# A change to a kernel

A Trainium2 kernel in raw Bass. Each change is traced through the code before it is run; then its result is given, and at the end why.

## The inputs

From the reference program:

~~~python
D_MODEL = 1024
BATCH = 1
SEQ = 256
DEPTH = 1
DEC_BATCH = 8
DEC_SEQ = 4
PAST_LEN = 2048
PAGE_SIZE = 128
D_MIX = D_MODEL
SSD_WIDTH = D_MIX // 2
SSD_HEAD_DIM = 64
SSD_HEADS = SSD_WIDTH // SSD_HEAD_DIM
SSD_GROUPS = 2
HEADS_PER_GROUP = SSD_HEADS // SSD_GROUPS
D_STATE = 128
CONV_W = 4
CONV_DIM = SSD_WIDTH + 2 * SSD_GROUPS * D_STATE
SSD_CHUNK = 128
MLP_WIDTH = D_MIX - SSD_WIDTH
MLP_HEADS = 8
MLP_HEAD_DIM = MLP_WIDTH // MLP_HEADS
MLP_CHUNK = 128
IN_DIM = SSD_WIDTH + CONV_DIM + SSD_HEADS + 2 * MLP_WIDTH
N_EXPERTS = 32
TOP_K = 4
D_FF = D_MODEL
SWIGLU_LIMIT = 7.0
SWIGLU_ALPHA = 1.702
MOE_BLOCK = 128
PLE_DIM = 256
EPS = 1e-6
kernel_name = "hymba_ssd_chunkmlp_moe_step"
~~~

The reference program's inputs, by name, type and shape:

~~~text
x_prompt: float32 [1, 256, 1024]
x_sample: float32 [8, 4, 1024]
state_ssm: float32 [1, 8, 8, 64, 128]
state_conv: float32 [1, 8, 3, 1024]
p_prompt: float32 [1, 1, 256, 256]
p_sample: float32 [1, 8, 4, 256]
norm_mix_g: float32 [1, 1024]
w_in: float32 [1, 1024, 2568]
conv_w: float32 [1, 4, 1024]
conv_b: float32 [1, 1024]
dt_bias: float32 [1, 8]
a_log: float32 [1, 8]
d_skip: float32 [1, 8]
ssd_norm_g: float32 [1, 512]
v_norm_g: float32 [1, 512]
v_norm_b: float32 [1, 512]
w_spatial: float32 [1, 8, 128, 128]
b_spatial: float32 [1, 8, 128]
mlp_out_g: float32 [1, 512]
w_out: float32 [1, 1024, 1024]
norm_moe_g: float32 [1, 1024]
w_router: float32 [1, 1024, 32]
b_router: float32 [1, 32]
w_up: float32 [1, 32, 1024, 2048]
b_up: float32 [1, 32, 2048]
w_down: float32 [1, 32, 1024, 1024]
b_down: float32 [1, 32, 1024]
norm_ple_g: float32 [1, 1024]
w_ple_gate: float32 [1, 1024, 1024]
w_ple_proj: float32 [1, 256, 1024]
norm_final_g: float32 [1024]
~~~

## The kernel

This version passes the check below. Parts that the changes do not touch are left out, as marked.

~~~python
from contextlib import ExitStack
import concourse.bass as bass
from concourse import mybir
ALU = mybir.AluOpType
ACT = mybir.ActivationFunctionType
AX_X = mybir.AxisListType.X
F32 = mybir.dt.float32
BF16 = mybir.dt.bfloat16
I32 = mybir.dt.int32
P = 128
D = 1024
KD = D // P
T_PROMPT, B_S, L_S = 256, 8, 4
T_S = B_S * L_S
T = T_PROMPT + T_S
ROWS = [128, 128, T_S]
TOK = [slice(0, 128), slice(128, 256), slice(256, T)]
NCH = 3
# ... lines 19 to 27 left out
LIMIT, ALPHA, EPS = 7.0, 1.702, 1e-6
NEG = -1e30
BIG = 3e38
def plan_psum():
    both = [(c, hf) for c in range(NCH) for hf in range(2)]
    jobs = [("gx", 1, None)]
    jobs += [(("xT", *ch), 1, None) for ch in both]
    jobs += [(("xbc", t), 2, b) for t, b in enumerate((7, 0, 1, 2))]
    jobs += [("rsb", 1, 3), ("dtT", 1, 4), ("par", 3, 5), ("dt", 3, 6), (("wT", 0), 1, 7), (("wT", 1), 1, 3), ("bT", 1, 0)]
    jobs += [("acum", 2, 4), ("acT", 1, 5), (("xbc", 4), 2, 6), ("acb2", 1, 2), ("decs", 1, 7)]
    jobs += [(("acb", q // GROUPS, q % GROUPS), 2, b) for q, b in enumerate((1, 3, 5, 0))]
    jobs += [(("xbc", t), 2, b) for t, b in ((5, 4), (6, 2), (7, 6))] + [("rep", 2, 1), (("z", 0), 1, 3)]
    jobs += [(("cv", 0), 1, 5), (("cv", 1), 1, 7)]
    jobs += [(("cb", c), 2, b) for c, b in enumerate((0, 4, 2))]
    jobs += [(("xtm", 0), 1, 6), (("btm", 0), 1, 1), (("xtm", 1), 1, 3), (("btm", 1), 1, 5), (("xtm", 2), 1, 7), (("btm", 2), 4, 0)]
    jobs += [("yos", 4, 6), (("z", 1), 1, 1)]
    jobs += [(("h0T", b), 1, (2, 3, 4, 5)) for b in range(B_S)]
    jobs += [(("st", c), 1, (7, 0)) for c in range(2)]
    jobs += [(("yd", 0), 1, 2), (("yd", 1), 1, 3), ("yo1", 1, 4), (("yd", 2), 1, 5)]
    jobs += [("zuv2", 3, 7)] + [(("ns", 0, t), 4, (2, 3, 4, 5)) for t in range(4)] + [(("v", 0), 1, 6)]
    jobs += [(("ns", 1, t), 4, (0, 1, 2, 3)) for t in range(4)] + [(("v", 1), 1, 7), ("hf", 1, 4)]
    jobs += [(("u", 0), 1, 5), (("u", 1), 1, 6)]
    few = (7, 6, 5)
    jobs += [(("cat", c, 0), 1, (2, 3, 4)) for c in ORDER] + [(("sp", n), 1, few) for n in (2, "a", "b")]
    jobs += [(("wo", 2), 4, 0)] + [(("wo", c, hf), 1, 1 + 2 * c + hf) for c in range(2) for hf in range(2)]
    jobs += [(("cat", c, 1), 1, few) for c in ORDER]
    jobs += [(("mT", 2, 0), 1, 5), (("mT", 2, 1), 1, 6), (("lgT", 2), 1, 7), (("lg", 2), 1, 0)]
    jobs += [(("mT", 0, 0), 1, 1), (("mT", 0, 1), 1, 2), (("lgT", 0), 1, 7), (("lg", 0), 1, 0), (("mT", 1, 0), 1, 5)]
# ... lines 56 to 62 stand in the diff
            place[name] = (list(full), list(free))
            continue
        if not isinstance(bank, int):
            banks = bank or tuple(range(8))
            turn[banks] = turn.get(banks, -1) + 1
            bank = banks[turn[banks] % len(banks)]
        place[name] = (bank, full[bank] + 1, free[bank], free[bank] + reads)
        full[bank] += 1
        free[bank] += reads
    return place
def build(nc, I, O):
    PS = plan_psum()
    ctx = ExitStack()
    with ctx:
# ... lines 77 to 81 left out
        h = sb("h", [P, NCH, D])
        aT = sb("aT", [P, KD, T])
# ... lines 84 to 113 left out
        ss_x, rs_x, ss_m, rs_m, ss_o, rs_o, ss_p, rs_p, ss_f, rs_f, rs_v, ss_f2 = (stat[:, n, :] for n in range(12))
# ... lines 115 to 162 left out
        rem = view(4608, NCH, D)
# ... lines 164 to 167 left out
        aT_flat = aT[:, :, :].rearrange("p k t -> p (k t)")
# ... lines 169 to 178 left out
        pp = view(17916, NCH, D)
        w_pp, prows, pT = view(17916, 2, D), view(19964, NCH, PLE), view(16844, 2, T)
# ... lines 181 to 185 left out
        pgs = view(10240, NCH, D)
        hn = view(4608, NCH, D)
        gfin = view(7680, D)
        yout = view(13312, NCH, D)
# ... lines 190 to 194 left out
        w_pg = ring[:, 0:8192].rearrange("p (k n) -> p k n", k=KD)
# ... lines 196 to 206 left out
        bank = [ctx.enter_context(nc.psum_tensor(f"bank{b}", [P, 512], F32)) for b in range(8)]
        bup_split = nc.dram_tensor("bup_split", [3, NE, 2 * FF + D], BF16, kind="Internal").ap()
        bank_full = [ctx.enter_context(nc.semaphore(f"bank_full{b}")) for b in range(8)]
        bank_free = [ctx.enter_context(nc.semaphore(f"bank_free{b}")) for b in range(8)]
        S = semaphores(
            "a_ok ach act_ready bias_in oh_ok oh_tab aex_ok anexp a0_free a0_full a1_free a1_full bmask_ok brow_in bs_in bup_in "
            "bup_parts bup_stored cmask_ok consts conv_ok cv_out dec_in dt_in sel8_ok dtabs dtadd dtexp dtln "
            "eac_ok fin_ss fss g_ok g_ready gex gf_in gl_ok g_in rdiag_ok rs_ok zuv_ok tap_ok nac_ok rsg_ok rsv_ok vz_ok pbr_in h0_in h0t_used hf_out hfin hss ident_ok idle_ok "
# ... lines 215 to 217 left out
            "gm_in pre_ok root_ok xact_ok xdtd_ok xt_full xt_ready y_full y_ok y_out ygs yn_ok yo_ok ysb_ok z_in")
# ... lines 219 to 233 left out
            b, _, _, after = PS[name]
            eng.wait_ge(bank_free[b], after)
        def scatter_reads(j):
            return sum(2 if SCATTER[m][0] == 2 else 1 for m in range(j % 2, j + 1, 2))
        def freed(name):
            return bank_free[PS[name][0]]
        PP, PP_BANK = [(2, None), (0, 0), (0, 1), (1, 0), (1, 1)], [3, 5, 6, 7, 0]
        PAIRS = BODY * MID // 2
# ... lines 242 to 248 stand in the diff
        hs3 = lambda ap: ap.rearrange("p (h d) -> p h d", d=HD)
        def over(ap, shape):
            return ap.unsqueeze(2).to_broadcast(shape)
        block = ctx.enter_context(nc.Block())
        @block.sync
        def _(sp):
            xr = I["x_prompt"].rearrange("a (c p) d -> p (a c) d", p=P)
# ... lines 256 to 371 left out
            for x in range(BODY):
                fetch(n_more * NE + BODY * last + x, BODY * last + x, x)
            sp.wait_ge(S["up_full"], n_pass * (2 * NE))
            wpg = I["w_ple_gate"][0].rearrange("(k p) n -> p k n", p=P)
            for q in range(2):
                sp.dma_start(w_pg[:, 4 * q:4 * q + 4, :], wpg[:, 4 * q:4 * q + 4, :]).then_inc(pw_in[q], 16)
            sp.wait_ge(S["h_ok"], 6)
            sp.dma_start(gfin, I["norm_final_g"].partition_broadcast(P)).then_inc(S["gf_in"], 16)
# ... lines 380 to 386 stand in the diff
                    else:
                        sp.dma_start(O["y_sample"].rearrange("b s d -> (b s) d")[:, half], yout[0:T_S, 2, half])\
                          .then_inc(S["y_out"], 16)
            sp.wait_ge(S["y_out"], 32 * NCH)
        @block.gpsimd
        def _(pool):
            n_done = [0]
            def step(ins):
                n_done[0] += 1
                ins.then_inc(S["pch"], 1)
                pool.wait_ge(S["pch"], n_done[0])
# ... lines 398 to 458 left out
            pool.dma_start(O["new_conv_prompt"][0, 0], cv[T_S - 3:T_S, :]).then_inc(S["cv_out"], 16)
            for t in range(1, L_S):
                at = 2 * T_S - B_S + B_S * t
                pool.dma_start(O["new_conv_sample"][0, :, t - 1, :], cv[at:at + B_S, :]).then_inc(S["cv_out"], 16)
# ... lines 463 to 465 left out
            pool.dma_start(O["new_ssm_sample"][0].rearrange("b h q n -> b (h q) n").rearrange("b (t p) n -> p b t n", p=P),
                           h0).then_inc(S["ns_out"], 16)
            stored(pool, "hf")
            pool.dma_start(O["new_ssm_prompt"][0, 0].rearrange("h q n -> (h q) n").rearrange("(t p) n -> p t n", p=P),
                           xdt[:, 0, :].rearrange("p (t n) -> p t n", t=4)).then_inc(S["hf_out"], 16)
            pool.wait_ge(S["vn_ok"], 3)
            pool.dma_start(O["new_chunk_v_sample"][0].rearrange("b s d -> (b s) d"), vs[0:T_S, 2, :])\
# ... lines 473 to 493 left out
            def row_rstd(n):
                c = ORDER[n]
                out, sums = rs_o[:, c:c + 1], ss_o[:, c:c + 1]
                v, t = nwt[:, 0, 0:1], nwt[:, 1, 0:1]
                pool.wait_ge(S["hss"], n + 1)
                step(pool.tensor_scalar(v, sums, 1.0 / D, EPS, ALU.mult, ALU.add))
# ... lines 500 to 519 left out
        def _(pe):
            def open_bank(name):
                b, _, before, _ = PS[name]
                if before:
                    pe.wait_ge(bank_free[b], before)
                return bank[b]
            def close_bank(name, mm):
                mm.then_inc(bank_full[PS[name][0]], 1)
# ... lines 528 to 534 left out
            o = open_bank("gx")
            for k in range(KD):
                mm = pe.transpose(o[:, k:k + 1], prow[0:1, k * P:(k + 1) * P], ident[0:1, 0:1])
            close_bank("gx", mm)
            def transposed(name, src, c, k0=0):
                o = open_bank(name)
# ... lines 541 to 544 left out
                close_bank(name, mm)
            def rows_product(tag, c, w, ks=range(KD), first=True, last=True, src=aT, halves=(0, 1), split=False):
                for hf in ((None,) if c == 2 else halves):
                    name = (tag, 2) if c == 2 else (tag, c, hf)
                    o = open_bank(name) if first else bank[PS[name][0]]
                    sums = 2 if split and c == 2 else 1
                    for k in ks:
                        start, stop = first and k - ks[0] < sums, last and ks[-1] - k < sums
                        for f in ((0, 1) if c == 2 else (hf,)):
                            at = T_S * (2 * (k % sums) + f)
                            out = o[at:at + T_S, :] if c == 2 else o[:, :]
                            mm = pe.matmul(out, src[:, k, TOK[c]], w[:, k, 512 * f:512 * f + 512], start=start, stop=stop)
                    if last:
                        close_bank(name, mm)
# ... lines 559 to 565 left out
            def cleared(name):
                o = open_bank(name)
                pe.matmul(o[:, :], idle_rows[:, 0:P], idle_rows[:, 0:512], start=True, stop=True)
                return o
            def project_xbc(ts, ks=range(KD)):
                for t in ts:
                    o = open_bank(("xbc", t)) if ks[0] == 0 else bank[PS[("xbc", t)][0]]
                    for k in ks:
                        pe.wait_ge(xbc_in[k // 2], 16)
                        mm = pe.matmul(o[:, 0:T], w_xbc[:, k, t * P:(t + 1) * P], aT[:, k, :],
                                       start=(k == 0), stop=(k == KD - 1))
                    if ks[-1] == KD - 1:
                        close_bank(("xbc", t), mm)
# ... lines 579 to 585 left out
            o = open_bank("rsb")
            for c in range(NCH):
                mm = pe.matmul(o[:, TOK[c]], ones[0:ROWS[c], :], rdiag[0:ROWS[c], c, 0:ROWS[c]], start=True, stop=True)
            close_bank("rsb", mm)
            pe.wait_ge(S["dt_in"], 16)
            o = cleared("dtT")
            for k in range(KD):
                at = T_S * (k % 4)
                mm = pe.matmul(o[at:at + HEADS, 0:T], w_dt[:, k, :], aT[:, k, :], start=(k < 4), stop=(k >= 4))
            close_bank("dtT", mm)
            pe.wait_ge(S["par_in"], 16 * 7)
            o = open_bank("par")
# ... lines 598 to 601 left out
            close_bank("par", mm)
# ... lines 603 to 605 left out
            o = open_bank("dt")
            for c in range(NCH):
                mm = pe.matmul(o[0:ROWS[c], 8 * c:8 * c + 8], dtT[:, TOK[c]], sel8, start=True, stop=True)
            close_bank("dt", mm)
            project_xbc((1, 2), range(4, 8))
            pe.wait_ge(S["wmask"], 1)
            for q in range(2):
                o = open_bank(("wT", q))
                for j in range(4):
                    mm = pe.transpose(o[:, j * P:(j + 1) * P], wsp[:, 4 * q + j, :], ident[:, :])
                close_bank(("wT", q), mm)
            pe.wait_ge(S["bs_in"], 16)
            o = open_bank("bT")
            close_bank("bT", pe.transpose(o[:, 0:MHEADS], bsn[0:MHEADS, :], ident[0:MHEADS, 0:MHEADS]))
# ... lines 620 to 622 left out
            o = open_bank("acum")
# ... lines 624 to 627 left out
            close_bank("acum", mm)
# ... lines 629 to 633 left out
            close_bank("acT", mm)
            project_xbc((4,))
            pe.wait_ge(S["a_ok"], 1)
            o = open_bank("acb2")
# ... lines 638 to 640 left out
            close_bank("acb2", mm)
            pe.wait_ge(S["aex_ok"], 1)
            o = open_bank("decs")
            for t in range(4):
                mm = pe.matmul(o[:, 8 * t:8 * t + 8], aex[0:T_S, t * P:(t + 1) * P], seq_s[:, :], start=True, stop=True)
            close_bank("decs", mm)
            stored(pe, "acT")
            outs = [open_bank(("acb", q // GROUPS, q % GROUPS)) for q in range(4)]
            for q in range(4):
                r = slice(T_S * q, T_S * q + T_S)
                mm = pe.matmul(outs[q][:, :], ones[r, :], bd[r, :], start=True, stop=True)
                close_bank(("acb", q // GROUPS, q % GROUPS), mm)
# ... lines 653 to 655 left out
            o = open_bank("rep")
            pe.matmul(o[0:T_S, 0:32], rep4[:, :], wspT[0:L_S, :, 0:L_S], start=True, stop=True)
            mm = pe.matmul(o[0:T_S, 32:40], rep4[:, :], bsp[0:L_S, :], start=True, stop=True)
            close_bank("rep", mm)
            def project_step(tag, n, c, k):
                if k == 0:
                    pe.wait_ge(S[tag + "_in"], 16)
                    open_bank((tag, c))
                mm = pe.matmul(bank[PS[(tag, c)][0]][:, :], aT[:, k, TOK[c]], w_zuv[n][:, k, :],
# ... lines 665 to 758 left out
            close_bank("zuv2", mm)
# ... lines 760 to 765 left out
            o = open_bank("hf")
            for t in range(4):
                mm = pe.transpose(o[:, t * P:(t + 1) * P], hs2[:, t * P:(t + 1) * P], ident[:, :])
            close_bank("hf", mm)
# ... lines 770 to 776 left out
            o = open_bank(("sp", 2))
# ... lines 778 to 780 left out
            close_bank(("sp", 2), mm)
            pe.wait_ge(S["vn_ok"], 3)
            for q in range(2):
                o = open_bank(("sp", "ab"[q]))
# ... lines 785 to 788 left out
                close_bank(("sp", "ab"[q]), mm)
# ... lines 790 to 806 left out
            def turned_logits(c, ks=range(KD)):
                o = open_bank(("lgT", c)) if ks[0] == 0 else bank[PS[("lgT", c)][0]]
                for k in ks:
# ... lines 810 to 812 left out
                    mm = pe.matmul(o[at:at + NE, 0:ROWS[c]], wrt[:, k, :], aT[:, k, TOK[c]], start=(k < 4), stop=(k >= 4))
                if ks[-1] == KD - 1:
                    close_bank(("lgT", c), mm)
            def logits(c):
                stored(pe, ("lgT", c))
                o = open_bank(("lg", c))
                close_bank(("lg", c), pe.matmul(o[0:ROWS[c], 0:NE], lgs[:, TOK[c]], sel32, start=True, stop=True))
# ... lines 820 to 846 left out
            o = open_bank("pos")
# ... lines 848 to 850 left out
            close_bank("pos", mm)
# ... lines 852 to 878 left out
            o = open_bank("pos1")
# ... lines 880 to 886 left out
            close_bank("pos1", mm)
# ... lines 888 to 915 left out
            def scatter(m, jobs):
                for j in jobs:
# ... lines 918 to 921 left out
                    for f in ((hf,) if c < 2 else (0, 1)):
                        mm = pe.matmul(o[:, :] if c < 2 else o[T_S * f:T_S * f + T_S, :], gselT[:, TOK[c]],
                                       ysb[:, 512 * f:512 * f + 512], start=True, stop=True)
                    mm.then_inc(s_full[j % 2], 1)
            def expert(q, x, add_before, first=False):
# ... lines 927 to 953 left out
                if odd:
                    pe.wait_ge(S["g_ok"], i + 1)
                    pe.wait_ge(S["a1_free"], 3 * m + 2)
                    for c in range(NCH):
                        mm = pe.transpose(bank[7][:, TOK[c]], gsel[0:ROWS[c], c, :], ident[0:ROWS[c], 0:ROWS[c]])
# ... lines 959 to 995 left out
            for k in range(2):
                for c in range(NCH):
                    mm = pe.transpose(bank[k][:, TOK[c]], prows[0:ROWS[c], c, k * P:(k + 1) * P], ident[0:ROWS[c], 0:ROWS[c]])
# ... lines 999 to 1004 left out
            for (c, hf), b in zip(PP, PP_BANK):
                for k in range(2):
                    for f in ((0, 1) if c == 2 else (hf,)):
                        out = bank[b][T_S * f:T_S * f + T_S, :] if c == 2 else bank[b][:, :]
                        mm = pe.matmul(out, pT[:, k, TOK[c]], w_pp[:, k, 512 * f:512 * f + 512],
# ... lines 1010 to 1022 left out
            for j, ((c, hf), b) in enumerate(zip(SCATTER, LAST_BANK)):
                for f in ((hf,) if c < 2 else (0, 1)):
                    mm = pe.matmul(bank[b][:, :] if c < 2 else bank[b][T_S * f:T_S * f + T_S, :], gselT[:, TOK[c]],
# ... lines 1026 to 1030 left out
                transposed(("nT", c, 1), h, c, 4)
            for c in ORDER:
                stored(pe, ("nT", c, 0))
                stored(pe, ("nT", c, 1))
                if c == 2:
                    pe.wait_ge(pw_in[0], 16)
                    rows_product("pg", 2, w_pg, range(4), last=False, split=True)
                    pe.wait_ge(pw_in[1], 16)
# ... lines 1039 to 1050 stand in the diff
            def step(ins):
                n_done[0] += 1
                ins.then_inc(S["ach"], 1)
                act.wait_ge(S["ach"], n_done[0])
            act.dma_start(prow[0:1, :], I["norm_mix_g"]).then_inc(S["g_in"], 16)
            act.dma_start(prow[1:25, :], I["state_conv"][0].rearrange("b k n -> (b k) n")).then_inc(S["par_in"], 16)
            act.dma_start(prow[25:29, :], I["conv_w"][0]).then_inc(S["par_in"], 16)
            act.dma_start(prow[29:30, :], I["conv_b"]).then_inc(S["par_in"], 16)
            act.dma_start(prow[30:31, 0:SSD], I["ssd_norm_g"]).then_inc(S["par_in"], 16)
            act.dma_start(prow[30:31, SSD:D], I["mlp_out_g"]).then_inc(S["par_in"], 16)
# ... lines 1061 to 1075 left out
            act.activation(rsb, o[:, 0:T], ACT.Copy).then_inc(freed("rsb"), 1)
            o = filled(act, "dtT")
            act.activation(dtT, o[:, 0:T], ACT.Copy).then_inc(freed("dtT"), 1)
            o = filled(act, "par")
            act.wait_ge(freed("par"), PS["par"][2] + 2)
            act.activation(xps[:, :, 0:3, :],
                           o[:, 0:33 * KD].rearrange("p (k n) -> p k n", k=KD)[:, :, 1:25]
                           .rearrange("p k (b j) -> p k j b", b=B_S), ACT.Copy).then_inc(freed("par"), 1)
# ... lines 1084 to 1087 left out
            def first_tap(t):
                stored(act, ("xbc", t))
                for out, src in zip(conv_out(t), (xp[:, t, 0:T_PROMPT], xps[:, t, 0:L_S, :])):
                    act.activation(out, src, ACT.Identity, bias=pf[:, t, 4:5], scale=pf[:, t, 0:1]).then_inc(S["tap_ok"], 1)
            first_tap(0)
            act.wait_ge(S["dtabs"], 1)
            act.activation(dtb, dta, ACT.Exp, scale=-1.0).then_inc(S["dtexp"], 1)
# ... lines 1095 to 1100 left out
            for q in range(2):
                o = filled(act, ("wT", q))
                act.activation(wspT[:, 4 * q:4 * q + 4, :].rearrange("p h i -> p (h i)"), o[:, :], ACT.Copy)\
# ... lines 1104 to 1112 left out
            def decays(c, g):
                stored(act, ("acb", c, g))
                for hh in range(HPG * g, HPG * g + HPG):
                    act.activation(lmat[c][:, hh, :], lmat[c][:, hh, :], ACT.Exp, bias=nacum[:, c, hh:hh + 1])\
# ... lines 1117 to 1124 left out
            for hh in range(HEADS):
                act.activation(lmat_s[:, hh, :], lmat_s[:, hh, :], ACT.Exp, bias=nacum_s[:, hh:hh + 1]).then_inc(S["lexp"], 1)
            first_tap(7)
            def conv_silu(ts):
                for t in ts:
# ... lines 1130 to 1134 left out
            act.activation(zs[:, 0, :], o[:, :], ACT.Silu, scale=rs_x[:, 0:1]).then_inc(freed(("z", 0)), 1)
            for hf in range(2):
                o = filled(act, ("cv", hf))
                act.activation(cv[0:CV_ROWS, 512 * hf:512 * hf + 512], o[0:CV_ROWS, :], ACT.Copy).then_inc(freed(("cv", hf)), 1)
            for c in range(NCH):
                r = slice(0, ROWS[c])
                o = filled(act, ("xtm", c))
                act.activation(xs[r, c, :], o[r, :], ACT.Copy).then_inc(freed(("xtm", c)), 1)
                o = filled(act, ("btm", c))
                if c < 2:
                    act.activation(btm[r, c, :, :].rearrange("p g n -> p (g n)"), o[r, 0:256], ACT.Copy)\
                       .then_inc(freed(("btm", c)), 1)
                else:
                    for t in range(4):
                        g = t // 2
                        act.activation(b4[T_S * t:T_S * t + T_S, :], o[r, N_ST * g:N_ST * g + N_ST], ACT.Copy)\
                           .then_inc(freed(("btm", c)), 1)
            def gelu(name, c, dst):
                o = filled(act, (name, c))
                act.activation(dst[:, c, :], o[:, :], ACT.Gelu_apprx_tanh, scale=rs_x[:, c:c + 1]).then_inc(freed((name, c)), 1)
            for b in range(B_S):
# ... lines 1156 to 1158 left out
                act.activation(h0t[:, b % 4, :], o[:, :], ACT.Copy).then_inc(freed(("h0T", b)), 1)
            o = filled(act, ("z", 1))
            act.activation(zs[:, 1, :], o[:, :], ACT.Silu, scale=rs_x[:, 1:2]).then_inc(freed(("z", 1)), 1)
# ... lines 1162 to 1177 left out
            for c in ORDER:
                r = slice(0, ROWS[c])
                for g in range(GROUPS):
                    part = xs[r, c, 256 * g:256 * g + 256]
                    act.activation(part, part, ACT.Copy, scale=rs_g[r, 2 * c + g:2 * c + g + 1]).then_inc(S["yn_ok"], 1)
            gelu("v", 1, vs)
            o = filled(act, "hf")
            act.activation(xdt[:, 0, :], o[:, :], ACT.Copy).then_inc(freed("hf"), 1)
            act.wait_ge(S["rsv_ok"], 1)
            for c in ORDER:
                r = slice(0, ROWS[c])
                act.activation(vs[r, c, :], vs[r, c, :], ACT.Identity, bias=nmr[r, c:c + 1], scale=rs_v[r, c:c + 1])\
# ... lines 1190 to 1193 left out
            for n, c in enumerate(ORDER):
                r = slice(0, ROWS[c])
                act.wait_ge(S["mix_ok"], n + 1)
                squares(junk[r, :], us[r, c, :], ss_m[r, c:c + 1], "mss", n)
            def row_squares(n):
# ... lines 1199 to 1202 left out
                squares(rem[r, c, :], h[r, c, :], ss_o[r, c:c + 1], "hss", n)
            def half_squares(hf):
                stored(act, ("wo", 1, hf))
                half = slice(512 * hf, 512 * hf + 512)
                squares(rem[:, 1, half], h[:, 1, half], (ss_o, ss_f2)[hf][:, 1:2], "hss", 2 + hf)
            def part(n, k):
                c = ORDER[n]
                r = slice(0, ROWS[c])
                if k == 0:
                    act.wait_ge(S["rso_ok"], n + 1)
                    act.activation(mbs[r, :] if c == 2 else mbf[:, c, 0, :], h[r, c, :], ACT.Copy,
                                   scale=rs_o[r, c:c + 1]).then_inc(S["m1_ok"], 1)
                else:
                    act.wait_ge(S["r1_ok"], n + 1)
                    r1 = slice(T_S, 2 * T_S) if c == 2 else r
                    act.activation(mbs[r1, :] if c == 2 else mbf[:, c, 1, :], rem[r1, c, :], ACT.Copy).then_inc(S["m2_ok"], 1)
            def logits_out(c):
                o = filled(act, ("lgT", c))
                act.activation(lgs[:, TOK[c]], o[:, 0:ROWS[c]], ACT.Copy).then_inc(freed(("lgT", c)), 1)
            def gate_exp(n):
# ... lines 1223 to 1225 left out
                act.activation(ex[r, c, 0:NE], lgt[r, c, 0:NE], ACT.Exp, bias=top4[r, c, 7:8]).then_inc(S["gex"], 1)
# ... lines 1227 to 1237 left out
            act.activation(aT[:, 0:4, TOK[1]], o[:, :].rearrange("p (k t) -> p k t", k=4), ACT.Copy).then_inc(freed(("mT", 1, 0)), 1)
            act.activation(rs_m[:, 0:1], ss_x[:, 1:2], ACT.Sqrt)
# ... lines 1240 to 1242 left out
            act.activation(rs_m[:, 0:1], ss_f2[:, 1:2], ACT.Sqrt, bias=ss_o[:, 1:2], scale=1.0 / D).then_inc(S["root_ok"], 1)
# ... lines 1244 to 1251 left out
            def expert(q, x):
                i, m, odd = BODY * q + x, 2 * q + x // 2, x % 2
                act.wait_ge(S["act_ready"], 2 * i + 1)
                for n in range(2):
                    act.wait_ge(S["g_ready"], 2 * i + 1 + n)
                    act.activation(sq[:, 256 * n:256 * n + 256], sg[:, 256 * n:256 * n + 256], ACT.Sigmoid,
                                   scale=ALPHA).then_inc(S["sig_ready"], 1)
                if odd:
                    act.wait_ge(S["a1_full"], 3 * m + 2)
                    act.activation(gselT, bank[7][:, 0:T], ACT.Copy).then_inc(S["a1_free"], 1)
                act.wait_ge(S["y_full"], i + 1)
                act.wait_ge(S["a0_full"], i + 1)
                act.activation(actT[:, 0:2, :, :].rearrange("p f a s -> p (f a s)"), bank[3][:, 0:2 * P], ACT.Copy)\
                   .then_inc(S["a0_free"], 1)
                act.wait_ge(S["a1_full"], 3 * m + 2 * odd + 1)
                act.activation(actT[:, 2:4, :, :].rearrange("p f a s -> p (f a s)"), bank[7][:, 0:2 * P], ACT.Copy)\
                   .then_inc(S["a1_free"], 1)
                act.wait_ge(S["y_full"], i + 2)
                act.activation(ysb[CAP * odd:CAP * odd + CAP, 0:512], bank[4][0:CAP, :], ACT.Copy)\
# ... lines 1271 to 1276 left out
            for k in range(2):
                act.wait_ge(S["pt_full"], k + 1)
                act.activation(pT[:, k, :], bank[k][:, 0:T], ACT.Copy).then_inc(S["pt_free"], 1)
            act.wait_ge(S["pp_full"], 5)
            for hf in range(2):
                act.activation(pp[0:T_S, 2, 512 * hf:512 * hf + 512], bank[PP_BANK[0]][T_S * hf:T_S * hf + T_S, :], ACT.Copy)\
                   .then_inc(S["pp_free"], 1)
            act.activation(pp[:, 0, 512:], bank[PP_BANK[2]][:, :], ACT.Copy).then_inc(S["pp_free"], 1)
# ... lines 1285 to 1289 left out
            jt = view(3072, D)
# ... lines 1291 to 1295 left out
            for hf in range(2):
                half = slice(512 * hf, 512 * hf + 512)
                act.wait_ge(S["pg_sum"], hf + 1)
                act.activation(pgs[0:T_S, 2, half], pgs[0:T_S, 2, half], ACT.Sigmoid, scale=rs_p[0:T_S, 2:3])\
# ... lines 1300 to 1302 left out
            def gate_0(hf):
                o = filled(act, ("pg", 0, hf))
                act.activation(pgs[:, 0, 512 * hf:512 * hf + 512], o[:, :], ACT.Sigmoid, scale=rs_p[:, 0:1])\
                   .then_inc(freed(("pg", 0, hf)), 1)
            def row_end(n, hf):
                c = ORDER[n]
                r = slice(0, ROWS[c])
                half = slice(512 * hf, 512 * hf + 512)
                act.wait_ge(S["hfin"], 2 * n + hf + 1)
                squares(jt[r, half], h[r, c, half], (ss_f, ss_f2)[hf][r, c:c + 1], "fin_ss", 2 * n + hf)
# ... lines 1313 to 1315 left out
            row_end(1, 0)
            gate_0(1)
            row_end(1, 1)
            def last_gate(n):
                o = filled(act, ("pg", 1, n))
                piece = PIECES[n]
                act.activation(pgs[:, 1, piece], o[:, 0:piece.stop - piece.start], ACT.Sigmoid, scale=rs_p[:, 1:2])\
                   .then_inc(freed(("pg", 1, n)), 1)
# ... lines 1324 to 1342 stand in the diff
            n_done = [0]
            def put(ins):
                n_done[0] += 1
                ins.then_inc(S["vch"], 1)
                return n_done[0]
            def after(n):
                dve.wait_ge(S["vch"], n)
            def step(ins):
                after(put(ins))
            tt, ts, stt = dve.tensor_tensor, dve.tensor_scalar, dve.scalar_tensor_tensor
            def rstd(out, sums, total, sem=None):
                w = out.shape[-1]
                v, t = nwt[:, 0, 0:w], nwt[:, 1, 0:w]
                step(ts(v, sums, 1.0 / total, EPS, ALU.mult, ALU.add))
                step(ts(out.bitcast(I32), v.bitcast(I32), -0.5, float(0x5f3759df), ALU.mult, ALU.add))
                if w == 1:
                    step(ts(v, v, -0.5, None, ALU.mult))
# ... lines 1360 to 1381 left out
            def turned(tag, g, order):
                for c, hf in order:
                    o = filled(dve, (tag, c, hf))
                    n = ROWS[c]
                    tt(aT[:, 4 * hf:4 * hf + 4, TOK[c]], o[:, 0:4 * n].rearrange("p (k t) -> p k t", k=4),
# ... lines 1387 to 1390 left out
            rstd(rs_x, ss_x, D, "rs_ok")
            dve.wait_ge(S["rs_ok"], 1)
            for c in range(NCH):
                r = slice(0, ROWS[c])
                ts(rdiag[r, c, 0:ROWS[c]], ident[r, 0:ROWS[c]], rs_x[r, c:c + 1], None, ALU.mult).then_inc(S["rdiag_ok"], 1)
            for n in range(1, 3):
                n_rep = put(dve.tensor_copy(rs_x[T_S * n:T_S * n + T_S, 2:3], rs_x[0:T_S, 2:3]))
# ... lines 1398 to 1407 left out
            def convolve(t):
# ... lines 1409 to 1413 left out
                for j in range(1, 4):
                    for n in range(2):
# ... lines 1416 to 1420 left out
                        else:
                            last[n] = put(ins)
# ... lines 1423 to 1433 left out
            ts(dtc, dtb, 1.0, None, ALU.add).then_inc(S["dtadd"], 1)
            dve.wait_ge(S["dtadd"], 1)
            n = put(ts(dta, dtc, -1.0, None, ALU.add))
# ... lines 1437 to 1440 left out
            step(ts(dtc, dta, 0.0, None, ALU.is_equal))
# ... lines 1442 to 1453 left out
            for t in range(4):
                n_seq = put(dve.tensor_copy(seq4[T_S * t:T_S * t + T_S, :], seq_s[:, :]))
# ... lines 1456 to 1466 left out
            ts(nacum, acum[:, 0:2, :], -1.0, None, ALU.mult).then_inc(S["nac_ok"], 1)
            ts(nacum_s, acum[0:T_S, 2, :], -1.0, None, ALU.mult).then_inc(S["nac_ok"], 1)
# ... lines 1469 to 1509 left out
            for c in range(NCH):
# ... lines 1511 to 1520 left out
                n_skip = put(tt(hs3(xs[r, c, :]), hs3(xs[r, c, :]), over(pb[r, 16:24], [n, HEADS, HD]), ALU.mult))
# ... lines 1522 to 1535 left out
            n_yos = put(tt(hs3(yoff2[0:T_S, :]), hs3(yoff2[0:T_S, :]), over(eac[0:T_S, 2, :], [T_S, HEADS, HD]), ALU.mult))
# ... lines 1537 to 1572 left out
            def v_stats(c):
                r = slice(0, ROWS[c])
                stored(dve, ("v", c) if c < 2 else "zuv2")
                return put(dve.bn_stats(bn[r, c, :], vs[r, c, :]))
# ... lines 1577 to 1581 left out
            ts(o[three, :], o[three, :], rs_x[three, 2:3], None, ALU.mult).then_inc(S["zuv_ok"], 1)
# ... lines 1583 to 1590 left out
            for c in range(NCH):
                r = slice(0, ROWS[c])
                n = put(dve.bn_aggr(mv[r, c, :], bn[r, c, :]))
# ... lines 1594 to 1597 left out
            for n, c in enumerate(ORDER):
                r = slice(0, ROWS[c])
                dve.wait_ge(S["vz_ok"], n + 1)
                n_gain = put(tt(vs[r, c, :], vs[r, c, :], vgb[r, 0, :], ALU.mult))
# ... lines 1602 to 1625 left out
            for n, c in enumerate(ORDER):
                r = slice(0, ROWS[c])
                dve.wait_ge(S["mss"], n + 1)
                rstd(rs_m[:, c:c + 1], ss_m[:, c:c + 1], MLP)
                ts(us[r, c, :], us[r, c, :], rs_m[r, c:c + 1], None, ALU.mult).then_inc(S["m_ok"], 1)
# ... lines 1631 to 1647 left out
            def rest(n, k):
# ... lines 1649 to 1652 left out
                if k == 1:
                    dve.wait_ge(S["m1_ok"], n + 1)
                    stt(rem[r1, c, :], h[r, c, :], rs_o[r, c:c + 1], parts[0][r, :],
# ... lines 1656 to 1659 left out
            def turned_rows(c, halves=(0, 1)):
                for hf in halves:
                    o = filled(dve, ("mT", c, hf))
                    n = ROWS[c]
                    dve.tensor_copy(aT[:, 4 * hf:4 * hf + 4, TOK[c]], o[:, 0:4 * n].rearrange("p (k t) -> p k t", k=4))\
                       .then_inc(freed(("mT", c, hf)), 1)
            def choose(n):
# ... lines 1667 to 1670 left out
                stt(lgt[r, c, 0:NE], o[r, 0:NE], rs_o[r, c:c + 1], brow[r, :], ALU.mult, ALU.add).then_inc(freed(("lg", c)), 1)
# ... lines 1672 to 1676 left out
                ts(top4[r, c, 7:8], top8[r, c, 0:1], -1.0, None, ALU.mult).then_inc(S["ngm_ok"], 1)
# ... lines 1678 to 1687 left out
            def places(p, cs=slice(0, NCH)):
                return put(ts(pos_t[:, cs, NE * p:NE * p + NE], prk[:, cs, 0:NE], float(-1 - CAP * p), None, ALU.add))
# ... lines 1690 to 1704 left out
            pre, pre2 = ss_o[:, 1:2], nwt[:, 0, 2:3]
            dve.wait_ge(S["hss"], 3)
            step(ts(pre, pre, 1.0 / D, EPS, ALU.mult, ALU.add))
            ts(pre2, pre, -0.5, None, ALU.mult).then_inc(S["pre_ok"], 1)
            choose(1)
            dve.wait_ge(S["mask_ok"], 2)
            put(tt(mask_0, mask_b[:, 0, 0:1], rs_o[:, 0:1], ALU.mult))
            n_cols = put(dve.tensor_copy(mask_2, mask_b[0:T_S, 2, 0:1]))
            residual(2, (1,))
            def select_2(t):
                ts(sel[T_S * t:T_S * t + T_S, 0, 2, :], iota[0:T_S, :], pos[0:T_S, NE:NE + 1], mask_2, ALU.is_equal, ALU.mult)\
# ... lines 1716 to 1718 left out
            ts(sel_rs[:, 0, :], iota[:, :], pos[:, 0:1], mask_0, ALU.is_equal, ALU.mult).then_inc(S["sel0_ok"], 1)
# ... lines 1720 to 1722 left out
            root, half_v, t = rs_o[:, 1:2], nwt[:, 0, 0:1], nwt[:, 1, 0:1]
            n_half = put(ts(half_v, ss_f2[:, 1:2], -0.5 / D, pre2, ALU.mult, ALU.add))
            select_2(1)
            dve.wait_ge(S["root_ok"], 1)
            n = put(dve.reciprocal(root, rs_m[:, 0:1]))
            select_2(2)
            after(n)
            n = put(stt(t, root, half_v, root, ALU.mult, ALU.mult))
            put(dve.memset(sel[3 * T_S:, 0, 2, :], 0.0))
# ... lines 1732 to 1735 left out
            step(tt(mask_rs, mask_b[:, 1, 0:1], rs_o[:, 1:2], ALU.mult))
            o = filled(dve, "pos1")
            ts(sel_rs[:, 1, :], iota[:, :], o[:, 0:1], mask_rs, ALU.is_equal, ALU.mult)\
# ... lines 1739 to 1769 left out
            step(ts(npf[0:1, 1:PASSES], thr[:, :], npf[0:1, 0:1], None, ALU.is_lt))
            step(dve.tensor_reduce(npf[0:1, 5:6], npf[0:1, 1:PASSES], AX_X, ALU.add))
            step(ts(npf[0:1, 6:7], npf[0:1, 5:6], 1.0, None, ALU.add))
            dve.tensor_copy(npi[:, 1:2], npf[0:1, 5:6]).then_inc(S["npass_ok"], 1)
            dve.tensor_copy(npi[:, 0:1], npf[0:1, 6:7]).then_inc(S["npass_ok"], 1)
            for n, c in enumerate(ORDER):
# ... lines 1776 to 1780 left out
                step(ts(gat[r, c, 0:NE], gat[r, c, 0:NE], grec[r, c:c + 1], None, ALU.mult))
            for p in range(PASSES):
                if p:
                    places(p)
                n = put(dve.tensor_copy(gate_t[:, :, NE * p:NE * p + NE], gat[:, :, 0:NE]))
# ... lines 1786 to 1797 left out
            def expert(q, x, add_before):
# ... lines 1799 to 1806 left out
                for n in range(2):
                    dve.wait_ge(S["up_full"], 2 * i + 1 + n)
                    cols = bank[n][:, :].rearrange("p (f two) -> p f two", two=2)
                    half = slice(256 * n, 256 * n + 256)
                    ts(sg[:, half], cols[:, :, 0], LIMIT, None, ALU.min).then_inc(S["g_ready"], 1)
                    ts(sl[:, half], cols[:, :, 1], LIMIT, -LIMIT, ALU.min, ALU.max).then_inc(S["up_free"], 1)
                    dve.wait_ge(S["up_free"], 2 * i + 2 + n)
                    stt(sl[:, half], sl[:, half], 1.0, sg[:, half], ALU.add, ALU.mult).then_inc(S["gl_ok"], 1)
                    dve.wait_ge(S["gl_ok"], 2 * i + 1 + n)
                    dve.wait_ge(S["sig_ready"], 2 * i + 1 + n)
                    tt(act_h[:, half], sl[:, half], sq[:, half], ALU.mult).then_inc(S["act_ready"], 1)
# ... lines 1818 to 1842 left out
            rstd(rs_p[:, 2:3], ss_p[:, 2:3], D, "rs_p_ok")
            dve.wait_ge(S["fss"], 3)
            dve.wait_ge(S["rs_p_ok"], 1)
            rstd(rs_p[:, 0:2], ss_p[:, 0:2], D, "rs_p_ok")
            def gated(n, halves=(0, 1)):
                c = ORDER[n]
                r = slice(0, ROWS[c])
                for hf in halves:
                    half = slice(512 * hf, 512 * hf + 512)
                    if c == 2:
                        dve.wait_ge(S["pg_sig"], hf + 1)
                    else:
                        stored(dve, ("pg", c, hf))
                    step(tt(pgs[r, c, half], pgs[r, c, half], pp[r, c, half], ALU.mult))
                    tt(h[r, c, half], h[r, c, half], pgs[r, c, half], ALU.add).then_inc(S["hfin"], 1)
            def final(n):
                c = ORDER[n]
                r = slice(0, ROWS[c])
                dve.wait_ge(S["fin_ss"], 2 * n + 2)
                step(tt(ss_f[:, c:c + 1], ss_f[:, c:c + 1], ss_f2[:, c:c + 1], ALU.add))
                rstd(rs_f[:, c:c + 1], ss_f[:, c:c + 1], D)
                for hf in range(2):
                    half = slice(512 * hf, 512 * hf + 512)
                    stt(yout[r, c, half], h[r, c, half], rs_f[r, c:c + 1], gfin[r, half], ALU.mult, ALU.mult)\
                        .then_inc(S["yo_ok"], 1)
            o = filled(dve, ("pg", 2))
            for hf in range(2):
                half = slice(512 * hf, 512 * hf + 512)
                dve.tensor_copy(pgs[0:T_S, 2, half], o[T_S * hf:T_S * hf + T_S, :]).then_inc(freed(("pg", 2)), 1)
            for hf in range(2):
                half = slice(512 * hf, 512 * hf + 512)
                dve.wait_ge(freed(("pg", 2)), PS[("pg", 2)][2] + 1 + hf)
                tt(pgs[0:T_S, 2, half], pgs[0:T_S, 2, half], o[T_S * (2 + hf):T_S * (3 + hf), :], ALU.add)\
                    .then_inc(S["pg_sum"], 1)
            gated(0)
            gated(1, (0,))
            dve.wait_ge(S["gf_in"], 16)
            final(0)
            gated(1, (1,))
            final(1)
            for n, piece in enumerate(PIECES):
                stored(dve, ("pg", 1, n))
# ... lines 1885 to 1901 stand in the diff
            step(stt(t, root, half_v, root, ALU.mult, ALU.mult))
# ... lines 1903 to 1909 stand in the diff
        "w_ple_gate", "w_ple_proj", "norm_final_g"]
_OUTS = [("y_prompt", (1, T_PROMPT, D)), ("y_sample", (B_S, L_S, D)),
         ("new_ssm_prompt", (1, 1, HEADS, HD, N_ST)), ("new_conv_prompt", (1, 1, 3, CONV)),
         ("new_ssm_sample", (1, B_S, HEADS, HD, N_ST)), ("new_conv_sample", (1, B_S, 3, CONV)),
         ("new_chunk_v_sample", (1, B_S, L_S, MLP))]
def kernel(**inputs):
    import numpy as _np
    import concourse.bacc as _bacc
# ... lines 1918 to 1920 left out
    for name in _INS:
        a = _np.ascontiguousarray(inputs[name])
        arrays[f"in_{name}_dram"] = a
        ins[name] = nc.dram_tensor(f"in_{name}_dram", a.shape, mybir.dt.from_np(a.dtype), kind="ExternalInput").ap()
# ... lines 1925 to 1929 left out
~~~

## The check

Each version is built for the chip and then run in the instruction-level simulator with its race detector on. The run must end, and the outputs must be finite and agree with the reference within bounds. A version can fail by a data race, a semaphore race, a deadlock, NaN or inf, wrong values, a read of memory that it has not written, or a refusal by the build. The simulator fills memory that was never written with NaN and refuses most reads of bytes that still belong to an earlier tile. The race detector takes semaphore waits and drains, with what follows from them, as order. Queue order serves between TensorE's matmuls and transposes, except in the row-tile case below; on another engine it does not order a compute instruction's write after an earlier compute instruction's read, whatever the distance. It also counts as data races, when nothing orders them, two engines on one PSUM bank and 32-partition quadrant, reads included; two matmuls from different row tiles of one tiling mode into one bank and quadrant; and two Pool instructions in which different Q7 cores both read or both write the same 16 partitions, the cores being counted from each operand's start partition. A wait on an engine's compute instruction covers its earlier compute instructions. Most reads of SBUF or PSUM bytes last written under another tensor's name are refused, padding included.

## Change 1, to the kernel above

~~~diff
--- before.py
+++ after.py
@@ -56,7 +56,7 @@
     jobs += [("pos", 4, 6), (("mT", 1, 1), 1, 7), (("lgT", 1), 1, 3), (("lg", 1), 1, 4), ("pos1", 3, 3), ("end_moe", 0, None)]
     jobs += [(("nT", 2, 0), 1, 2), (("nT", 2, 1), 1, 4), (("nT", 0, 0), 1, 7), (("nT", 0, 1), 1, 5)]
     jobs += [(("nT", 1, 0), 1, 6), (("nT", 1, 1), 1, 0)]
-    jobs += [(("pg", 2), 2, 3)] + [(("pg", *ch), 1, b) for ch, b in (((0, 0), 1), ((0, 1), 2), ((1, 0), 4), ((1, 1), 5), ((1, 2), 6))]
+    jobs += [(("pg", 2), 2, 3)] + [(("pg", *ch), 1, b) for ch, b in (((0, 0), 1), ((0, 1), 2), ((1, 0), 4), ((1, 1), 5), ((1, 2), 6), ((1, 3), 3))]
     place, full, free, turn = {}, [0] * 8, [0] * 8, {}
     for name, reads, bank in jobs:
         if name == "end_moe":
@@ -242,7 +242,8 @@
         BANK_END = PS["end_moe"]
         LAST_BANK = [5, 6, 0, 1, 3]
         XT0_BANKS = (2, 5)
-        PIECES = [slice(0, 512), slice(512, 768), slice(768, 1024)]
+        SPLIT = 384
+        PIECES = [slice(0, 512), slice(512, 768), slice(768, 896), slice(896, 1024)]
         N_CONST = 9
         CV_ROWS = T_S + (L_S + 3) * B_S
         CH = [(c, hf) for c in range(NCH) for hf in range(2)]
@@ -380,7 +381,7 @@
             ypr = O["y_prompt"].rearrange("a (c p) d -> p (a c) d", p=P)
             for n, c in enumerate(ORDER):
                 for hf in ((1,) if c == 1 else (0, 1)):
-                    half = slice(512 * hf, 512 * hf + 512)
+                    half = slice(SPLIT, D) if c == 1 else slice(512 * hf, 512 * hf + 512)
                     sp.wait_ge(S["yo_ok"], 5 if c == 1 else 2 * n + hf + 1)
                     if c < 2:
                         sp.dma_start(ypr[:, c, half], yout[:, c, half]).then_inc(S["y_out"], 16)
@@ -1039,12 +1040,12 @@
                     rows_product("pg", 2, w_pg, range(4, 8), first=False, split=True)
                 else:
                     rows_product("pg", c, w_pg, halves=(0, 1) if c == 0 else (0,))
-            for n in range(2):
-                o = open_bank(("pg", 1, 1 + n))
+            for n in range(1, len(PIECES)):
+                o = open_bank(("pg", 1, n))
                 for k in range(KD):
-                    mm = pe.matmul(o[:, 0:256], aT[:, k, TOK[1]], w_pg[:, k, 512 + 256 * n:768 + 256 * n],
+                    mm = pe.matmul(o[:, 0:PIECES[n].stop - PIECES[n].start], aT[:, k, TOK[1]], w_pg[:, k, PIECES[n]],
                                    start=(k == 0), stop=(k == KD - 1))
-                close_bank(("pg", 1, 1 + n), mm)
+                close_bank(("pg", 1, n), mm)
         @block.scalar
         def _(act):
             n_done = [0]
@@ -1324,19 +1325,17 @@
             def last_squares(n):
                 act.wait_ge(S["hfin"], 5 + n)
                 squares(jt[:, PIECES[n]], h[:, 1, PIECES[n]], (ss_f, ss_f2, ss_m)[n][:, 1:2], "fin_ss", 4 + n)
-            last_gate(0)
-            last_squares(0)
-            last_gate(1)
-            last_squares(1)
-            last_gate(2)
+            for n in range(len(PIECES) - 1):
+                last_gate(n)
+                last_squares(n)
+            last_gate(len(PIECES) - 1)
             act.activation(rs_m[:, 2:3], ss_p[:, 1:2], ACT.Sqrt)
-            last_squares(2)
-            act.wait_ge(S["fin_ss"], 7)
+            act.wait_ge(S["fin_ss"], 8)
             act.wait_ge(S["pre_ok"], 2)
-            act.activation(rs_m[:, 0:1], ss_m[:, 1:2], ACT.Sqrt, bias=rs_o[:, 0:1], scale=1.0 / D).then_inc(S["root_ok"], 1)
+            act.activation(rs_m[:, 0:1], ss_o[:, 1:2], ACT.Sqrt, bias=rs_o[:, 0:1], scale=1.0 / D).then_inc(S["root_ok"], 1)
             act.wait_ge(S["rs_p_ok"], 3)
-            step(act.activation(yout[:, 1, 0:512], yout[:, 1, 0:512], ACT.Copy, scale=rs_f[:, 1:2]))
-            act.dma_start(O["y_prompt"].rearrange("a (c p) d -> p (a c) d", p=P)[:, 1, 0:512], yout[:, 1, 0:512])\
+            step(act.activation(yout[:, 1, 0:SPLIT], yout[:, 1, 0:SPLIT], ACT.Copy, scale=rs_f[:, 1:2]))
+            act.dma_start(O["y_prompt"].rearrange("a (c p) d -> p (a c) d", p=P)[:, 1, 0:SPLIT], yout[:, 1, 0:SPLIT])\
                .then_inc(S["y_out"], 16)
         @block.vector
         def _(dve):
@@ -1885,17 +1884,21 @@
                 step(tt(pgs[:, 1, piece], pgs[:, 1, piece], pp[:, 1, piece], ALU.mult))
                 tt(h[:, 1, piece], h[:, 1, piece], pgs[:, 1, piece], ALU.add).then_inc(S["hfin"], 1)
                 dve.wait_ge(S["hfin"], 5 + n)
+                if n == len(PIECES) - 1:
+                    dve.tensor_tensor_reduce(pgs[:, 1, piece], h[:, 1, piece], h[:, 1, piece], 1.0, 0.0,
+                                             ALU.mult, ALU.add, ss_o[:, 1:2]).then_inc(S["fin_ss"], 1)
                 n_gain = put(tt(yout[:, 1, piece], h[:, 1, piece], gfin[:, piece], ALU.mult))
-                if n == 1:
-                    dve.wait_ge(S["fin_ss"], 6)
+                if n == len(PIECES) - 2:
+                    dve.wait_ge(S["fin_ss"], 7)
                     pre, pre2 = rs_o[:, 0:1], rs_o[:, 1:2]
                     step(tt(ss_f[:, 1:2], ss_f[:, 1:2], ss_f2[:, 1:2], ALU.add))
+                    step(tt(ss_f[:, 1:2], ss_f[:, 1:2], ss_m[:, 1:2], ALU.add))
                     ts(pre, ss_f[:, 1:2], 1.0 / D, EPS, ALU.mult, ALU.add).then_inc(S["pre_ok"], 1)
                     dve.wait_ge(S["pre_ok"], 2)
                     step(ts(pre2, pre, -0.5, None, ALU.mult))
             root, half_v, t = rs_m[:, 1:2], nwt[:, 0, 0:1], nwt[:, 1, 0:1]
-            dve.wait_ge(S["fin_ss"], 7)
-            n_half = put(ts(half_v, ss_m[:, 1:2], -0.5 / D, pre2, ALU.mult, ALU.add))
+            dve.wait_ge(S["fin_ss"], 8)
+            n_half = put(ts(half_v, ss_o[:, 1:2], -0.5 / D, pre2, ALU.mult, ALU.add))
             dve.wait_ge(S["root_ok"], 2)
             step(dve.reciprocal(root, rs_m[:, 0:1]))
             after(n_half)
@@ -1903,7 +1906,7 @@
             after(n_gain)
             stt(rs_f[:, 1:2], t, 1.5, root, ALU.add, ALU.mult).then_inc(S["rs_p_ok"], 1)
             dve.wait_ge(S["rs_p_ok"], 3)
-            ts(yout[:, 1, 512:1024], yout[:, 1, 512:1024], rs_f[:, 1:2], None, ALU.mult).then_inc(S["yo_ok"], 1)
+            ts(yout[:, 1, SPLIT:D], yout[:, 1, SPLIT:D], rs_f[:, 1:2], None, ALU.mult).then_inc(S["yo_ok"], 1)
 _INS = ["x_prompt", "x_sample", "state_ssm", "state_conv", "p_prompt", "p_sample", "norm_mix_g", "w_in", "conv_w",
         "conv_b", "dt_bias", "a_log", "d_skip", "ssd_norm_g", "v_norm_g", "v_norm_b", "w_spatial", "b_spatial",
         "mlp_out_g", "w_out", "norm_moe_g", "w_router", "b_router", "w_up", "b_up", "w_down", "b_down", "norm_ple_g",
~~~

### Trace

**Step 1. The hunks in order.**
- Plan: adds job `("pg", 1, 3)`, one read, bank 3, after `(("pg", 2), 2, 3)`.
- Constants: `SPLIT = 384`; `PIECES` grows from three to four: 0:512, 512:768, 768:896, 896:1024.
- SP: the store of row chunk 1 takes columns 384:1024, with the wait `yo_ok >= 5` unchanged.
- PE: the last loop runs n = 1, 2, 3 with widths 256, 128, 128; banks 5, 6, 3.
- ACT: gates 0..3 and squares 0..2; waits `fin_ss >= 8`; the root reads `ss_o[:, 1:2]`; it scales and stores columns 0:384.
- DVE: on the last piece a `tensor_tensor_reduce` writes `pgs` and `ss_o[:, 1:2]` and increments `fin_ss`. The partial sum moves to n = 2 and adds `ss_m`. The final scaling covers 384:1024.

**Step 2. Piece widths and columns.** Does the PE loop cover the weight columns once? For n = 1 it takes `w_pg[:, k, 512:768]`, for n = 2 768:896, for n = 3 896:1024. Piece 0 comes from `rows_product(... halves=(0,))`. `last_gate(n)` reads `o[:, 0:piece.stop - piece.start]`, which are the same widths. Each output starts at column 0 of its own bank, so 256 and 128 fp32 values fit. Coverage closes.

**Step 3. The count of `hfin`.** `gated(0)` gives 1, 2; `gated(1, (0,))` 3; `gated(1, (1,))` 4; the pieces 5, 6, 7, 8. `dve.wait_ge(S["hfin"], 5 + n)` asks for 5..8, and ACT's `last_squares(n)` for 5..7. All are reachable.

**Step 4. `fin_ss`, now incremented by two engines.** Could the DVE increment meet a wait meant for ACT's? ACT gives 1..4 in `row_end` and 5, 6, 7 in `last_squares(0..2)`. At n = 2 DVE runs `dve.wait_ge(S["fin_ss"], 7)`, which needs all seven of ACT's. DVE's own increment belongs to n = 3, later in its program, so it can only be the eighth. Both waits for 8 therefore need that one increment. The order is fixed and the count closes.

**Step 5. Deadlock at n = 2.** DVE waits for 7 while ACT must run `last_gate(2)` and `last_squares(2)`. The gate needs only PE's bank 6, and the squares need `hfin >= 7`, incremented by DVE's add just before that wait. ACT then runs `last_gate(3)`, which DVE awaits by `stored(dve, ("pg", 1, n))`. There is no cycle.

**Step 6. The new reduction.** Its output is `pgs[:, 1, 896:1024]`, last read by the add into `h`, whose `hfin` increment DVE waits for (8) before the reduction. The same wait orders the `h` read. The operands are all SBUF tensors on 128 partitions. `ss_o[:, 1:2]` was `pre` in the MoE part; its reader on ACT there ended in `root_ok`, on which DVE waited. The following gain product reads `h` and writes `yout`, so it does not touch the reduction's outputs. The consumers of `ss_o` on both engines wait for `fin_ss >= 8`. The Trainium skill does not give this builder's argument list; the printed arguments (scale 1.0, scalar 0.0, mult, add, accumulator) look consistent with a product sum.

**Step 7. The sum and the root.** Pieces 0, 1, 2 land in `ss_f`, `ss_f2`, `ss_m` and are added in two waited steps before `pre = sum / D + EPS`. The root takes `ss_o / D + pre`, the whole mean square plus EPS. `half_v = ss_o * (-0.5 / D) + pre2` agrees with it. `pre_ok` reaches 2 as before.

**Step 8. The stores.** ACT handles 0:384 and DVE 384:1024, each after `rs_p_ok >= 3`. DVE's `after(n_gain)` covers the last gain product and the earlier ones, and comes before the `rs_p_ok` increment. SP stores 384:1024 after `yo_ok` 5. The halves are disjoint and complete.

**Step 9. Bank 3.** Is `("pg", 1, 3)` opened only once every read of `("pg", 2)` is over? `open_bank` waits for `bank_free[3] >= before`, and `before` counts the two reads that the plan gives `("pg", 2)`. The reads of that bank by DVE are four:
- two `dve.tensor_copy(pgs[0:T_S, 2, half], o[T_S * hf:...])`, each with `.then_inc(freed(("pg", 2)), 1)`;
- two `tt(pgs[0:T_S, 2, half], ..., o[T_S * (2 + hf):T_S * (3 + hf), :], ALU.add)`, each with `.then_inc(S["pg_sum"], 1)`.

The adds read partitions 64:96 and 96:128 of bank 3 and do not increment `bank_free[3]`. The value PE waits for is reached by the second copy, which comes before both adds in DVE's program. A wait on an instruction covers earlier ones, so it covers the copies and not the adds. In the old plan nothing followed `("pg", 2)` in bank 3, so two reads sufficed.

**Step 10. Another path that could order them.** PE's other waits between `("pg", 2)` and `("pg", 1, 3)`: banks 1, 2, 4, 5, 6, freed by earlier contents of those banks (the `nT` tiles and what came before them), and the `stored(pe, ("nT", ...))` and `pw_in` waits. By the plan none of these is freed by an instruction after the adds: `("pg", 0, 0)` on bank 1 through `("pg", 1, 2)` on bank 6 are each the first `pg` tile in their bank. The printed PE lines never wait for `pg_sum`, `hfin` or `pg_sig`. So nothing orders PE's write after the adds.

**Step 11. What the overlap means.** `pe.matmul(o[:, 0:128], ...)` writes all 128 partitions of bank 3, including columns 0:128 of partitions 64:128, which the first add reads. The second add also reads the same bank. The Trainium skill's PSUM page says engines must be guarded by bank and quadrant, with no arbitration by hardware. PE reaches this tile only after five other products, so the adds would usually be done; but elapsed time is not an order to the detector.

**Step 12. Forecast.** The semaphores, sums and stores close. The unordered pair is PE's write of `("pg", 1, 3)` against DVE's `pg_sum` adds reading bank 3, present on every schedule as a missing order. A refusal of the new reduction by the build is possible but has no printed support. The forecast is a data race on PSUM bank 3.

Verdict before the run: it fails with a data race (chance of passing: 7 in 100).

### Result

The version failed with a data race.

~~~text
PsumBankConflict: PSUM bank conflict (core 0): PE WRITE(bank3) and the earlier DVE READ(bank3) both use PSUM bank 3, partitions 64-95, and nothing orders them: the earlier instruction is DVE instruction #916 and engine PE is only synchronized with DVE instructions through #915.
Prior Instruction I-5898 : DVE TensorTensor wait:S[bank_free3]>=25 out=[dt.float32@arena_set+12288:[[21504, 32], [1, 512]]] in=[dt.float32@arena_set+12288:[[21504, 32], [1, 512]], dt.float32@bank3_set+32768:[[512, 32], [1, 512]]] op=AluOpType.add  update:S[pg_sum]++1
Current Instruction I-3775 :  PE Matmult wait:S[bank_free3]>=26 out=[dt.float32@bank3_set:[[512, 128], [1, 128]]] in=[dt.float32@ring_set+896:[[24576, 128], [1, 128]], dt.float32@aT_set+128:[[2304, 128], [1, 128]]] start_tensor_calc=True stop_tensor_calc=False tile_size=(128, 128) tile_position=(0, 0) 
~~~

## Trying a fix

Step 9 found this. Instruction #916 is the first `pg_sum` add, reading bank 3 at partitions 64-95; PE's wait for `bank_free3` >= 26 reaches only #915, the second copy. The new tile needs a bank whose last reads are all counted, such as 7 after `("nT", 0, 0)`.

~~~diff
--- before.py
+++ after.py
@@ -57,5 +57,5 @@
     jobs += [(("nT", 2, 0), 1, 2), (("nT", 2, 1), 1, 4), (("nT", 0, 0), 1, 7), (("nT", 0, 1), 1, 5)]
     jobs += [(("nT", 1, 0), 1, 6), (("nT", 1, 1), 1, 0)]
-    jobs += [(("pg", 2), 2, 3)] + [(("pg", *ch), 1, b) for ch, b in (((0, 0), 1), ((0, 1), 2), ((1, 0), 4), ((1, 1), 5), ((1, 2), 6), ((1, 3), 3))]
+    jobs += [(("pg", 2), 2, 3)] + [(("pg", *ch), 1, b) for ch, b in (((0, 0), 1), ((0, 1), 2), ((1, 0), 4), ((1, 1), 5), ((1, 2), 6), ((1, 3), 7))]
     place, full, free, turn = {}, [0] * 8, [0] * 8, {}
     for name, reads, bank in jobs:
~~~

Bank 3 is not written again after `("pg", 2)`. In bank 7, `open_bank` waits for the read of `("nT", 0, 0)`, as the other pieces do for their banks, and the plan adjusts the counts of both users of `("pg", 1, 3)`. No new wait can close a cycle. The remaining risk is the reduction into `ss_o`, which the first fault may have hidden: its accumulator semantics or an uncounted access in a left-out line. Chance of passing: 85 in 100.

The patched version passed the check.

The pass confirms that bank 7 takes the new tile without a conflict, and that no second fault stood behind the first, the reduction into `ss_o` included; the patched version was not run on a chip. The patch cures the fault: PE no longer writes bank 3 after `("pg", 2)`. It gives up nothing, since `stored(pe, ("nT", c, 0))` already awaits the earlier read of bank 7. That the one read of `("nT", 0, 0)` is counted rests on the end of `turned`, which is left out; the pass bears it out. The count of two for `("pg", 2)` still leaves out its adds, so a later tile in bank 3 would meet the same fault unless another wait ordered it after them.

## Why change 1 failed

The deciding rule is in the code, that the release a new write waits for must cover the last read unless another wait orders the write after it, and in the Trainium skill's PSUM page: a PE write against a VectorE read on one bank and quadrant is not arbitrated and raises `PSUM_COLLISION`. Before the change nothing followed `("pg", 2)` in bank 3, which protected the uncounted adds. A chip would be exposed too, to a collision or overwritten partial sums; whether the overlap occurs is a matter of timing, not run.

The trace in hindsight. The forecast was right, and by the true cause. Step 9 decided it. Step 10 closed the other paths, partly on lines left out; the message bears it out.

Step 11 is false in one place: "columns 0:128 of partitions 64:128, which the first add reads". The first add reads `o[T_S * (2 + hf):T_S * (3 + hf), :]` with hf = 0 and T_S = 32, so 64:96; the second reads 96:128.

The recounted numbers of steps 3, 4 and 8 hold: `hfin` 5 to 8, `fin_ss` 7 then 8, `yo_ok` 5. The doubt over `tensor_tensor_reduce` is settled for the build and the check, since the patched version keeps it and passes.

To carry over. When a change puts a new tile into a PSUM bank, list every read of the bank's previous tile and check that each of them, counted or not, is ordered before the new write, by the release it waits for or by another wait.
